# A change to a kernel

A Trainium2 kernel in raw Bass. Each change is traced through the code before it is run; then its result is given, and at the end why.

## The inputs

From the reference program:

~~~python
D_MODEL = 1024
BATCH = 1
SEQ = 1024
DEPTH = 1
PLE_DIM = 256
ATTN_HEADS = 8
ATTN_KV_HEADS = 2
ATTN_HEAD_DIM = 64
ATTN_GROUPS = ATTN_HEADS // ATTN_KV_HEADS
WINDOW = 128
ATTN_BLOCK = 128
ROPE_THETA = 10000.0
DN_HEADS = 4
DN_HEAD_DIM = 128
DN_CONV = 4
DN_CHUNK = 64
D_FF = 4 * D_MODEL
EPS = 1e-6
ATTN_Q = ATTN_HEADS * ATTN_HEAD_DIM
ATTN_KV = ATTN_KV_HEADS * ATTN_HEAD_DIM
DN_W = DN_HEADS * DN_HEAD_DIM
MIX_WIDTH = ATTN_Q + DN_W
SPLIT_SIZES = (ATTN_Q, ATTN_KV, ATTN_KV, DN_W, DN_W, DN_W, DN_W, DN_HEADS, DN_HEADS)
D_IN = sum(SPLIT_SIZES)
CONV_CH = 3 * DN_W
CHUNK = 64
N_META = 16
Q_BLOCK = 128
CONV_W = 256
CONV_K = 3
MLA_HEADS = 8
QK_NOPE = 64
QK_ROPE = 32
QK_HEAD = QK_NOPE + QK_ROPE
V_HEAD = 64
MLA_W = MLA_HEADS * V_HEAD
Q_RANK = 256
KV_RANK = 128
RET_HEADS = 4
RET_HEAD = 64
RET_W = RET_HEADS * RET_HEAD
D_MIX = CONV_W + MLA_W + RET_W
IN_SPLITS = (CONV_W, CONV_W, CONV_W, CONV_W, Q_RANK, KV_RANK, QK_ROPE, MLA_W, RET_W, RET_W, RET_W, RET_W)
def setup_inputs(seed=0):
    out = dict(first_inputs(seed))
    for name, value in second_inputs(seed + 1).items():
        if name != "x":
            out[name + "_2"] = value
    return out
def setup_inputs(seed=0):
    import zlib
    import numpy as np
    out = dict(_drawn_inputs(seed))
    spreads = {}
    factors = {'norm_mix': 3.377,
     'dn_norm': 5.652,
     'sinks': 8.0,
     'norm_mlp': 2.946,
     'norm_ple': 173.474,
     'conv_b_2': 33.397,
     'q_a_norm_2': 8.0,
     'kv_a_norm_2': 8.0,
     'q_norm_2': 8.0,
     'k_norm_2': 8.0,
     'ret_norm_2': 14.861}
    for name, (base, spread) in spreads.items():
        noise = np.random.default_rng([zlib.crc32(name.encode()), seed]).standard_normal(out[name].shape)
        drawn = base * np.exp(spread * noise) if base else spread * noise
        out[name] = __import__('jax').numpy.asarray(drawn.astype(out[name].dtype))
    for name, factor in factors.items():
        out[name] = (out[name] * factor).astype(out[name].dtype)
    return out
~~~

## The kernel

This version passes the check below. Parts that the changes do not touch are left out, as marked.

~~~python
from contextlib import ExitStack
import numpy as np
import concourse.bass as bass
from concourse import mybir
F32 = mybir.dt.float32
F32R = mybir.dt.float32r
ALU = mybir.AluOpType
ACT = mybir.ActivationFunctionType
AX = mybir.AxisListType
EPS = 1e-6
T = 1024
NB = 8
NMETA = 16
# ... lines 14 to 18 left out
    def up(self, *key):
        self.n += self.by
        self.values[key] = self.n
        return self.handle, self.by
    def at(self, *key):
        return self.handle, self.values[key] if self.counted else 0
# ... lines 25 to 31 left out
    def wait_ge(self, handle, value):
        if value > self.seen.get(handle, 0):
            self.seen[handle] = value
            self.engine.wait_ge(handle, value)
# ... lines 36 to 42 left out
    cols, at = {}, 0
# ... lines 44 to 50 left out
    cols, at = {}, 0
# ... lines 52 to 56 left out
    cols, at = {}, 0
# ... lines 58 to 62 left out
    cols, at = {}, 0
# ... lines 64 to 67 left out
def bc(a, shape):
    return a.to_broadcast(shape)
# ... lines 70 to 88 left out
    buffer, before, last, big = [], [], {}, 0
    for i, (name, r0, nk, c0, ncol) in enumerate(panels):
# ... lines 91 to 97 left out
def build(nc, ap, ctx):
    base = 16512
    def at(name, off, shape, dt=F32):
        return nc.alloc_sbuf_tensor_at(name, [128] + list(shape), dt, offset=base + off)
# ... lines 102 to 114 left out
    ident = fixed("ident", [128])
# ... lines 116 to 125 left out
    mx = [fixed(f"mx{i}", [40]) for i in range(2)]
# ... lines 127 to 131 left out
    XH = at("xh", x_at + 1024, [8, T], F32R)
    XL = at("xl", x_at + 33792, [8, T], F32R)
# ... lines 134 to 167 left out
    pe_mx, act_mx, dve_mx, pool_mx = (steps(f"{e}_mixers") for e in ("pe", "act", "dve", "pool"))
    pe_wo, act_wo, dve_wo, pool_wo = (steps(f"{e}_mixed") for e in ("pe", "act", "dve", "pool"))
# ... lines 170 to 204 left out
    def take(w, kind, key, *by):
        ring = rings[kind]
        bank_of[key] = ring[turns.get(kind, 0) % len(ring)]
        turns[kind] = turns.get(kind, 0) + 1
        return take_bank(w, bank_of[key], *by)
    def tile(*key):
        return bank[bank_of[key]] if key in bank_of else bank[0]
    panels = weight_panels()
    buffer, before = weight_buffers(panels)
# ... lines 214 to 216 left out
    def sp_weights(sp, w, upto):
        while turns.get("panel", 0) <= min(upto, len(panels) - 1):
            i = turns.get("panel", 0)
            turns["panel"] = i + 1
            name, r0, nk, c0, ncol = panels[i]
            src = ap[name][r0:r0 + 128 * nk, c0:c0 + ncol].rearrange("(k p) n -> p k n", p=128)
# ... lines 223 to 242 left out
    def pe_dense(pe, w, done, key, i, emptier, x, ready, nk=8, cols=HALVES, tl=0, step=128, behind=None, every=4, kind="dense", order=range(8), place=range(8)):
# ... lines 244 to 260 left out
    def pe_turn(pe, out_in):
        for out, in_ in out_in:
            p = in_.shape[0]
            t = pe.transpose(out, in_, ident[0:p, 0:p])
        return t
# ... lines 266 to 277 left out
    def input_sp(sp, hf, q):
        src = ap["x"][512 * hf:512 * hf + 512, 256 * q:256 * q + 256].rearrange("(b p) d -> p b d", p=128)
# ... lines 280 to 282 left out
        for k, hf in units:
# ... lines 284 to 296 left out
        for n, (k, hf) in enumerate(xunits):
# ... lines 298 to 308 left out
    def input_dve(dve, w):
        w.wait_ge(*ld_vec.at())
        for k, hf in xunits:
            cs = slice(512 * hf, 512 * hf + 512)
# ... lines 313 to 320 left out
        for hf in range(2):
# ... lines 322 to 325 left out
        for hf in range(2):
# ... lines 327 to 333 left out
        for hf in range(2):
            dve.tensor_tensor(dgx[hf][:], id4, bc(rx[:, 4 * hf:4 * hf + 4].unsqueeze(2), [128, 4, 128]), ALU.mult).then_inc(*dve_x.up("diag", hf))
    def stats_pe(pe, w, done, key, acc, ready, emptier, kind="misc"):
# ... lines 337 to 352 left out
    tv = M("tv", 16, [NB, 4, 128])
    tk = M("tk", 48, [NB, 128])
    tav = M("tav", 52, [NB, 128])
    fms1 = [M("fm0", 56, [T]), M("fm1", 60, [T])]
    tq = M("tq", 64, [NB, 512])
# ... lines 358 to 390 left out
        for n, (p, hf) in prep_of.items():
# ... lines 392 to 434 left out
    def delta_pe(pe, w, s, i):
# ... lines 436 to 465 left out
        elif s == "RB":
            p = take(w, "misc", ("RB", i), (dve_mx, ("R32", i)), (dve_mx, ("T32", i)))
            w.wait_ge(*act_mx.at("A", i))
# ... lines 469 to 480 left out
        elif s == "RB64":
            p = take(w, "misc", ("RB64", i), (dve_mx, ("R", i)))
            w.wait_ge(*act_mx.at("A64", i))
# ... lines 484 to 498 left out
        elif s == "S" and i < NB - 1:
            p = take(w, "misc", ("S", i), (dve_mx, ("S", i)))
            w.wait_ge(*act_mx.at("vn", i))
# ... lines 502 to 507 left out
    def delta_act(act, w, s, i):
# ... lines 509 to 523 left out
        elif s == "UR":
# ... lines 525 to 528 left out
            act.activation(Aw[:], tile("UR", i)[:, 0:256].rearrange("p (h s) -> p h s", h=4), ACT.Copy).then_inc(*act_mx.up("A", i))
        elif s == "UR64":
            w.wait_ge(*pe_mx.at("UR64", i))
            w.wait_ge(*pe_mx.at("RB", i))
            act.activation(Aw[:], tile("UR64", i)[:, 0:256].rearrange("p (h s) -> p h s", h=4), ACT.Copy).then_inc(*act_mx.up("A64", i))
        elif s == "kS" and i > 0:
# ... lines 535 to 539 left out
            c.then_inc(*act_mx.up("qs", i))
        elif s == "vn":
# ... lines 542 to 544 left out
            act.activation(vn[:], h4(tile("vn", i)), ACT.Copy).then_inc(*act_mx.up("vn", i))
    def delta_dve(dve, w, s, i):
# ... lines 547 to 556 left out
        elif s == "ms":
            w.wait_ge(*pool_in.at("mt", i))
            w.wait_ge(*dve_in.at("gdiff", i))
            dve.tensor_tensor(Lm[:], Lm[:], bc(C1("ms").unsqueeze(1), [128, 4, 128]), ALU.add).then_inc(*dve_in.up("ms", i))
# ... lines 561 to 588 left out
        elif s == "kS":
            if i == 0:
# ... lines 591 to 593 left out
                dve.tensor_copy(Xs[:], tv[:, i, :, :]).then_inc(*dve_mx.up("X", i))
# ... lines 595 to 610 left out
        elif s == "out":
# ... lines 612 to 615 left out
            else:
                w.wait_ge(*act_mx.at("qs", i))
# ... lines 618 to 620 left out
    def solve_dve(dve, w, j):
# ... lines 622 to 624 left out
        if j < 31:
# ... lines 626 to 628 left out
            dve.tensor_tensor(t, bc(Gb[:, j + 1:32, j:j + 1], [128, n, j]), bc(Gb[:, j:j + 1, 0:j], [128, n, j]), ALU.mult).then_inc(*dve_in.up("row times", j))
# ... lines 630 to 641 left out
    def delta_pool(pool, w, s, i):
        if s == "mix":
            return mix_pool(pool, w, *i)
        if s == "diag":
# ... lines 646 to 648 left out
            pool.tensor_tensor(Dgs[i % 2][:], id4, bc(gcum[:, 4 * i:4 * i + 4].unsqueeze(2), [128, 4, 128]), ALU.mult).then_inc(*pool_in.up("diag", i))
        elif s == "g":
# ... lines 651 to 655 left out
            pool.tensor_tensor(aEs[i % 2][:], Lw[i % 2][:], bc(C1("mt").unsqueeze(1), [128, 4, 128]), ALU.add).then_inc(*pool_in.up("mt", i))
# ... lines 657 to 664 left out
        elif s == "out":
            w.wait_ge(*dve_mx.at("o", i))
            w.wait_ge(*(pe_mx.at("S", i) if i < NB - 1 else pe_in.at("kT", i)))
            pool.tensor_tensor(tkh[:, i, :, :], tv[:, i, :, :], tv[:, i, :, :], ALU.mult).then_inc(*pool_mx.up("osq", i))
    def panel_turn_pe(pe, w, kind, j):
        i = in_panels.index((kind, j))
        if kind in ("k", "q", "v"):
# ... lines 672 to 674 left out
        for hf in range(2):
# ... lines 676 to 682 left out
        for i, (kind, j) in enumerate(in_panels):
# ... lines 684 to 740 left out
        for i, (kind, j) in enumerate(in_panels):
# ... lines 742 to 786 left out
    def project_dve(dve, w):
# ... lines 788 to 796 left out
        for i, (kind, j) in enumerate(in_panels):
# ... lines 798 to 841 left out
            if (kind, j) == ("k", 0):
                aa = ba[:, :, 4:8]
                w.wait_ge(*dve_in.at("turned", "ba", 0, 1))
                dve.tensor_tensor(aa, aa, bc(V("dtb").unsqueeze(1), [128, NB, 4]), ALU.add).then_inc(*dve_in.up("dt"))
# ... lines 846 to 853 left out
            if (kind, j) == ("k", 1):
# ... lines 855 to 859 left out
                dve.tensor_tensor(kdsc[:], p[:, 32:64], gcum[:], ALU.subtract).then_inc(*dve_in.up("kdsc"))
# ... lines 861 to 863 left out
    def rope(eng, w, view, nh, half, cos, sin, tmp, done, key):
# ... lines 865 to 874 left out
        eng.tensor_tensor(a, a, t[0], ALU.subtract).then_inc(*done.up(*key, "a"))
# ... lines 876 to 886 left out
    def project_pool(pool, w):
        pool.memset(fmc[:, 0:3], 0.0).then_inc(*pool_in.up("pad"))
        def key_norm(blocks):
            for b in blocks:
                pool.tensor_tensor(tkh[:, b, :, :], tkh[:, b, :, :], bc(sm["rk"][:, 4 * b:4 * b + 4].unsqueeze(2), [128, 4, 128]), ALU.mult
                                   ).then_inc(*pool_in.up("normed", "k", b))
# ... lines 893 to 900 left out
        for i, (kind, j) in enumerate(in_panels):
# ... lines 902 to 933 left out
    def project_sp(sp, w):
# ... lines 935 to 962 left out
        def inverse(i, tiles, src, sem):
            for q in range(4):
                a = 32 * q
                sp.dma_start(tiles[i % 2][a:a + 32, :, a:a + 32], src[a + 4 * i:a + 4 * i + 4].rearrange("h r s -> r h s")).then_inc(*sem[i % 2].up(i, q))
# ... lines 967 to 978 left out
        for i, (kind, j) in enumerate(in_panels):
# ... lines 980 to 1018 left out
                sp.dma_start(gate_d[g], fms1[(i - 1) % 2][:]).then_inc(*st_gate[g].up())
        w.wait_ge(*pe_mx.at("RB64", NB - 1))
        for g in range(2):
            w.wait_ge(*st_gate[g].at())
            sp.dma_start(zf[g][:], gate_d[g]).then_inc(*ld_zf[g].up())
        w.wait_ge(*pe_mx.at("vn", NB - 1))
        for n in range(2):
            residual_sp(sp, w, n)
# ... lines 1027 to 1032 stand in the diff
    lane_before = {b: lane[n - 1] for lane in lane_blocks for n, b in enumerate(lane) if n}
    lanes = ("even", "odd")
    def score(i, sl, n=256):
        a = 256 * (sl % 2)
        return score_rows[i % 2][:, sl // 2, a:a + n]
    def score_pair(i, c, n):
        return score_rows[i % 2][:, c, 0:512].rearrange("p (u s) -> p u s", u=2)[:, :, 0:n]
    def lane_steps(n):
        return [[("attend", i, s) for s in part] for i in lane_blocks[n] for part in ((0,), (1,), (2,), (3, 4), (5,), (6,), (7,), (8,))]
    def last_panel_steps():
        out = [[("keys", 0, 0)]] + lane_steps(0)[0:3]
        out[3] = out[3] + [("norm", 1, 0)]
        return [steps_ + [("mixed", 4 + t, 0)] for t, steps_ in enumerate(out)]
    def mixer_plan():
# ... lines 1047 to 1049 left out
        for b in range(4):
            slots[2 + b // 2].append(("norm", 1, 2 + b))
            slots[4 + b // 2].append(("mixed", 4 + b, 1))
            slots[6 + b // 2].append(("rope", b, 0))
        ahead = [lane_steps(0)[3:], lane_steps(1)]
        later = [(kind, k, 1) for k in range(4) for kind in ("mixed", "low")]
# ... lines 1056 to 1068 left out
        return sorted(slot, key=lambda step: 0 if step[0] == "norm" else place.get(step[2], 1) if step[0] == "attend" else 1)
    def mix_pe(pe, w, kind, i, s):
        lane = lanes[i % 2]
        if kind == "keys":
            w.wait_ge(*pool_in.at("rope", NB - 1))
            for hf in range(2):
                p = take(w, "dense", ("akT", hf), (act_mx, ("akT", hf)))
# ... lines 1076 to 1082 stand in the diff
            n = 128 * nk
            if s == 0:
                p = take(w, lane, ("aqT", i), (act_mx, ("aqT", i)))
                w.wait_ge(*pool_in.at("q rope", i))
                pe_turn(pe, [(p[:, 128 * c:128 * c + 128], tq[:, i, 128 * c:128 * c + 128]) for c in range(4)]).then_inc(*pe_mx.up("aqT", i))
            elif s in (1, 2):
                w.wait_ge(*act_mx.at("akT", 1))
                w.wait_ge(*act_mx.at("aqT", i))
                for kv in range(2):
                    p = take(w, lane, ("as", i, s, kv), (dve_mx, ("amax", i, s, kv)))
                    for u in range(2):
                        t = pe.matmul(p[:, 256 * u:256 * u + n], qTb[i % 2][64 * kv:64 * kv + 64, 2 * (s - 1) + u, :],
                                      kT[64 * kv:64 * kv + 64, 128 * (i + 1) - n:128 * (i + 1)], start=True, stop=True)
                    t.then_inc(*pe_mx.up("as", i, s, kv))
            elif s in (6, 7):
                w.wait_ge(*act_mx.at("aexp", i))
                for c in (2 * s - 12, 2 * s - 11):
                    p = take(w, lane, ("apT", i, c), (dve_mx if c % 2 else act_mx, ("apT", i, c)))
# ... lines 1101 to 1114 stand in the diff
            norm_act(act, w, i, s)
        elif kind == "keys":
            for hf in range(2):
                w.wait_ge(*pe_mx.at("akT", hf))
                act.activation(kT[:, 512 * hf:512 * hf + 512], tile("akT", hf), ACT.Copy).then_inc(*act_mx.up("akT", hf))
        elif kind == "values":
            for hf in range(2):
                w.wait_ge(*pe_in.at("turn", "av", 0, hf))
                act.activation(tav[:, 4 * hf:4 * hf + 4, :], bank4(tile("turn", "av", 0, hf)), ACT.Copy).then_inc(*act_in.up("turned", "av", 0, hf))
        elif kind == "mixed":
            mixed_act(act, w, (i,), s)
        elif kind == "attend":
            n = 128 if i == 0 else 256
            mm, ng, sk, dn, rc = (mx[i % 2][:, 8 * j:8 * j + 8] for j in range(5))
            if s == 0:
                w.wait_ge(*pe_mx.at("aqT", i))
                if i in lane_before:
                    w.wait_ge(*pe_mx.at("apv", lane_before[i]))
                act.activation(qTb[i % 2][:], tile("aqT", i).rearrange("p (c s) -> p c s", c=4), ACT.Copy).then_inc(*act_mx.up("aqT", i))
            elif s in (3, 4, 5):
                if s == 3:
                    w.wait_ge(*dve_mx.at("asink", i))
                    act.activation(sk, sk, ACT.Exp).then_inc(*act_mx.up("aes", i))
                for sl in {3: (0, 1, 2), 4: (3, 4, 5), 5: (6, 7)}[s]:
                    e = act.activation(score(i, sl, n), score(i, sl, n), ACT.Exp, bias=ng[:, sl:sl + 1], accum_out=dn[:, sl:sl + 1])
                    e.then_inc(*act_mx.up(*(("aexp", i) if sl == 7 else ("aexp", i, sl))))
            elif s in (6, 7):
                c = 2 * s - 12
# ... lines 1143 to 1148 stand in the diff
        elif kind == "mixed":
            mixed_gate(dve, w, i, s)
        elif kind == "low":
            mixed_low(dve, w, i, s)
        elif kind == "attend":
            n = 128 if i == 0 else 256
            mm, ng, sk, dn, rc = (mx[i % 2][:, 8 * j:8 * j + 8] for j in range(5))
            if s in (1, 2):
                w.wait_ge(*ld_c1.at())
                if i in lane_before:
                    w.wait_ge(*pe_mx.at("apv", lane_before[i]))
                for kv in range(2):
                    w.wait_ge(*pe_mx.at("as", i, s, kv))
                    for u in range(2):
                        sl = 2 * (2 * (s - 1) + u) + kv
                        t = dve.tensor_tensor_reduce(score(i, sl, n), tile("as", i, s, kv)[:, 256 * u:256 * u + n], C1("am")[:, 256 - n:256], 0.125,
                                                     V("sinks")[:, sl:sl + 1], ALU.add, ALU.max, mm[:, sl:sl + 1])
                        if u == 1:
                            t.then_inc(*dve_mx.up("amax", i, s, kv))
            elif s == 3:
                w.wait_ge(*dve_mx.at("amax", i, 2, 1))
                dve.tensor_scalar(ng, mm, -1.0, None, ALU.mult).then_inc(*dve_mx.up("aneg", i))
                dve.tensor_tensor(sk, V("sinks"), mm, ALU.subtract).then_inc(*dve_mx.up("asink", i))
            elif s == 5:
                w.wait_ge(*act_mx.at("aexp", i))
                dve.tensor_tensor(dn, dn, sk, ALU.add).then_inc(*dve_mx.up("aden", i))
                w.wait_ge(*dve_mx.at("aden", i))
                dve.reciprocal(rc, dn).then_inc(*dve_mx.up("arc", i))
            elif s in (6, 7):
                c = 2 * s - 11
# ... lines 1179 to 1192 stand in the diff
            w.wait_ge(*dve_mx.at("osum", 4 * h + 3))
            w.wait_ge(*dve_in.at("norm", "q"))
            dve.tensor_tensor(s_, s_, rq, ALU.mult).then_inc(*dve_mx.up("times q", h, 0))
            w.wait_ge(*dve_mx.at("times q", h, 0))
            dve.tensor_tensor(s_, s_, rq, ALU.mult).then_inc(*dve_mx.up("times q", h))
        elif s == 1:
            w.wait_ge(*act_mx.at("norm", h))
# ... lines 1200 to 1202 left out
        else:
            i = 4 * h + s - 2
            od = tv[:, i, :, :]
            w.wait_ge(*dve_mx.at("norm", h))
            w.wait_ge(*pool_mx.at("osq", i))
            dve.tensor_tensor(od, od, bc(sm["sso"][:, 4 * i:4 * i + 4].unsqueeze(2), [128, 4, 128]), ALU.mult).then_inc(*dve_mx.up("normed", i))
    def norm_act(act, w, h, s):
        if s == 0:
            s_ = sm["sso"][:, 16 * h:16 * h + 16]
            w.wait_ge(*dve_mx.at("times q", h))
# ... lines 1213 to 1223 stand in the diff
            w.wait_ge(*(ld_zf[k - 4].at() if k < 6 else pool_in.at("gain", k - 4)))
            if hf:
                w.wait_ge(*pool_wo.at("low", k, 0))
# ... lines 1227 to 1241 stand in the diff
        if kind == "mixed" and k >= 4:
            cs = slice(512 * hf, 512 * hf + 512)
            w.wait_ge(*act_wo.at("high", k, hf))
            pool.tensor_tensor(XL[:, k, cs], gat[k % 4][:], XH[:, k, cs].bitcast(F32), ALU.subtract).then_inc(*pool_wo.up("low", k, hf))
    hT = M("hT", 0, [8, T])
    h1_d = nc.dram_tensor("h1_d", (8, 128, T), F32).ap()
    yc_d = nc.dram_tensor("yc_d", (128, 2 * T), F32).ap()
    ro_d = nc.dram_tensor("ro_d", (128, 256 * NB), F32).ap()
    q_d = nc.dram_tensor("q_d", (NB, 128, 768), F32).ap()
    k_d = nc.dram_tensor("k_d", (NB + 1, 128, 768), F32).ap()
# ... lines 1252 to 1258 stand in the diff
    def residual_sp(sp, w, n):
        if n >= 2:
            w.wait_ge(*pe_wo.at("res", n - 2, 1))
        sp.dma_start(xr[n % 2][:], ap["x"][:, 128 * n:128 * n + 128].rearrange("(b p) d -> p b d", p=128)).then_inc(*ld_xr[n % 2].up(n))
    def wo_pe(pe, w):
        for t, (n, c0) in enumerate(wd_tiles):
            if c0 == 0:
                w.wait_ge(*ld_xr[n % 2].at(n))
                for hf in range(2):
                    p = take(w, "misc", ("res", n, hf), (act_wo, ("res", n, hf)))
                    pe_turn(pe, [(p[:, 128 * j:128 * j + 128], xr[n % 2][:, 4 * hf + j, :]) for j in range(4)]).then_inc(*pe_wo.up("res", n, hf))
            pe_dense(pe, w, pe_wo, ("wd", n), WD0 + n // 2, dve_wo, XD, lambda k, c: [pool_wo.at("low", 4 + k, c // 512)], nk=4, tl=128 * (n % 2), step=256,
                     cols=((c0, c0 + 512),), behind=each(wd_slots[2 * t:2 * t + 2], lambda *step: mix_pe(pe, w, *step)), every=2, kind="half")
# ... lines 1272 to 1279 stand in the diff
                act_split(act, w, wd_split[t])
            if c0 == 0:
                if n < 4:
                    w.wait_ge(*dve_mx.at("osum", 2 * n + 1))
                else:
                    w.wait_ge(*pe_wo.at("mixed", 7, n // 6))
                for hf in range(2):
                    w.wait_ge(*pe_wo.at("res", n, hf))
                    act.activation(hT[:, n, 512 * hf:512 * hf + 512], tile("res", n, hf), ACT.Copy).then_inc(*act_wo.up("res", n, hf))
# ... lines 1289 to 1307 left out
    def wo_square(act, w, n, c0):
        i = 2 * n + c0 // 512
        w.wait_ge(*dve_wo.at("ev", "wo", n, c0))
        if i >= 4:
            w.wait_ge(*pool_wo.at("sum", i - 4))
        act.activation(sqn[i % 4][:], hT[:, n, c0:c0 + 512], ACT.Square).then_inc(*act_wo.up("square", i))
    def joined(dve, w, name, n, c0, ready):
        d = hT[:, n, c0:c0 + 512]
        w.wait_ge(*pe_wo.at(name, n, c0))
        w.wait_ge(*ready)
        dve.tensor_tensor(d, d, tile(name, n, c0), ALU.add).then_inc(*dve_wo.up("ev", name, n, c0))
# ... lines 1319 to 1339 left out
    def wo_pool(pool, w):
# ... lines 1341 to 1343 left out
        w.wait_ge(*pe_wo.at("wo", 0, 512))
# ... lines 1345 to 1396 left out
    def difference_pool(pool, w, j):
        for c0 in (512, 0):
            w.wait_ge(*dve_wo.at("ev", "wo", 2 * j, c0))
        pool.tensor_tensor(opR[5][:, j], hT[:, 2 * j, 512:1024], hT[:, 2 * j, 0:512], ALU.subtract).then_inc(*pool_ml.up("difference", j))
    def x_high(act, w, i, j):
        n, half = {1: (2 * j, 0), 2: (2 * j + 1, 0), 3: (2 * j + 1, 512)}[i]
        act.activation(opH[i][:, j], hT[:, n, half:half + 512], ACT.Copy, scale=V("g_mlp")[:, n:n + 1]).then_inc(*act_ml.up("x high", i, j))
    def x_low(dve, w, i, j):
        w.wait_ge(*act_ml.at("x high", i, j))
# ... lines 1406 to 1413 left out
    def even_high(act, w, j):
        w.wait_ge(*pool_wo.at("low", 7, 1))
        w.wait_ge(*dve_wo.at("ev", "wo", 2 * j, 0))
# ... lines 1417 to 1419 left out
        act.activation(d, d, ACT.Copy, scale=V("g_mlp")[:, 2 * j:2 * j + 1]).then_inc(*act_ml.up("t1", j))
        w.wait_ge(*act_ml.at("t1", j))
        act.activation(opH[5][:, j], d, ACT.Copy).then_inc(*act_ml.up("x high", 5, j))
    def odd_high(act, w, j):
        w.wait_ge(*dve_wo.at("ev", "wo", 2 * j + 1, 512))
        w.wait_ge(*dve_wo.at("ev", "wo", 2 * j + 1, 0))
# ... lines 1426 to 1429 left out
    def second_high(act, w, j):
        w.wait_ge(*dve_ml.at("t2", j))
        act.activation(opH[6][:, j], opR[6][:, j], ACT.Copy).then_inc(*act_ml.up("x high", 6, j))
    def odd_low(dve, w, j):
        b = 2 * j + 1
        w.wait_ge(*dve_wo.at("ev", "wo", b, 512))
        w.wait_ge(*act_ml.at("t1", j))
        dve.scalar_tensor_tensor(opR[6][:, j], hT[:, b, 512:1024], V("g_mlp")[:, b:b + 1], opR[5][:, j], ALU.mult, ALU.subtract).then_inc(*dve_ml.up("t2", j))
# ... lines 1438 to 1441 left out
    def late_sum(dve, w, i, j):
        n = 2 * j if i == 7 else 2 * j + 1
        w.wait_ge(*pe_wo.end())
        w.wait_ge(*dve_ml.at("t2", j))
        dve.scalar_tensor_tensor(opR[i][:, j], hT[:, n, 0:512], V("g_mlp")[:, n:n + 1], opR[6][:, j], ALU.mult, ALU.subtract).then_inc(*dve_ml.up("t late", i, j))
    def late_high(act, w, i):
        w.wait_ge(*dve_ml.at("t late", i, 3))
        act.activation(opH[i][:], opR[i][:], ACT.Copy).then_inc(*act_ml.up("x high", i))
    def late_low(dve, w, i):
        if i == 6:
            w.wait_ge(*dve_ml.at("t late", 7, 3))
            w.wait_ge(*dve_ml.at("t late", 4, 3))
            w.wait_ge(*act_ml.at("x high", 6, 3))
        else:
            w.wait_ge(*act_ml.at("x high", i))
        dve.tensor_tensor(opL[i][:], opR[i][:], plain(opH[i]), ALU.subtract).then_inc(*dve_ml.up("x low", i))
    def up_high(act, w, q, i):
# ... lines 1459 to 1464 left out
        elif i == 5:
            w.wait_ge(*pe_wo.at("wo", 5, 0))
        elif i in (2, 3):
            w.wait_ge(*pe_wo.end())
        elif i in (7, 6):
# ... lines 1470 to 1473 left out
        act.activation(wsH[i][:], up_raw(q, i), ACT.Copy).then_inc(*act_ml.up("w high", q, i))
    def up_low(dve, w, q, i):
        if q >= NP:
            return
        w.wait_ge(*act_ml.at("w high", q, i))
        dve.tensor_tensor(wsL[i][:], up_raw(q, i), plain(wsH[i]), ALU.subtract).then_inc(*dve_ml.up("w low", q, i))
# ... lines 1480 to 1504 left out
    def normed_act(act, w, x, g, ks, ready, done, off=0, halves=(0, 512)):
        for k in ks:
            for c0 in halves:
                w.wait_ge(*ready(k, c0))
                act.activation(x[0][:, k, c0 + off:c0 + off + 512], hT[:, k, c0:c0 + 512], ACT.Copy, scale=g[:, k:k + 1]).then_inc(*done.up("high", k, c0))
    def normed_dve(dve, w, x, g, ks, ready, act_done, done, off=0, halves=(0, 512)):
        for k in ks:
            for c0 in halves:
                dh, dl = (t[:, k, c0 + off:c0 + off + 512] for t in x)
                w.wait_ge(*act_done.at("high", k, c0))
                w.wait_ge(*ready(k, c0))
                dve.scalar_tensor_tensor(dl, hT[:, k, c0:c0 + 512], g[:, k:k + 1], dh.bitcast(F32), ALU.mult, ALU.subtract).then_inc(*done.up("low", k, c0))
# ... lines 1517 to 1612 left out
    def up_relu(dve, w, q, c, src):
# ... lines 1614 to 1622 left out
        dve.scalar_tensor_tensor(buf(c, q), src, 0.0, RST[:, up_half[c]], ALU.max, ALU.mult).then_inc(*dve_ml.up("r", q, c))
# ... lines 1624 to 1773 left out
    def up_sp(sp, w):
        w.wait_ge(*dve_wo.at("ev", "wo", 1, 512))
        for f in range(2):
            up_load(sp, 1, f)
        for n in range(8):
            for c0 in (512, 0):
                w.wait_ge(*dve_wo.at("ev", "wo", n, c0))
            sp.dma_start(hm_d[n], hT[:, n, :]).then_inc(*st_h.up(n))
            if n == 4:
                w.wait_ge(*dve_w.at(29))
                up_load(sp, 0, 0)
                w.wait_ge(*pe_wo.at("wo", 5, 0))
# ... lines 1786 to 1816 left out
    def down_load(sp, w, g, n, i):
        if n == "a":
            u, dh = quarter_a[i]
            src = ap["w_down"][1024 * g:1024 * g + 1024, 512 * dh:512 * dh + 512].rearrange("(j u p) n -> u p j n", u=2, p=128)[u]
            sp.dma_start(slotR[n, i][:], src).then_inc(*ld_a[i].up(g))
# ... lines 1822 to 1859 left out
    def down_pe(pe, w):
        for s, (g, i, z) in enumerate(down_steps):
            h, xh = ring["a", s % 2], ring["b", s % 2]
            l, xl = slot["a", i], slot["b", i]
            for n in range(4):
# ... lines 1865 to 1872 left out
                for j in range(4):
                    cs = slice(128 * n, 128 * n + 128)
# ... lines 1875 to 1922 left out
    def down_read(dve, w, s, n):
# ... lines 1924 to 1927 left out
        d, src = Q2[:, n] if c == "q" else quarter(c, n), bank[4 * z + n]
# ... lines 1929 to 2064 left out
        for hf in range(2):
# ... lines 2066 to 2068 left out
        for hf in range(2):
            w.wait_ge(*pe_pl.at("p", k, hf))
            act.activation(pH[:, k, 512 * hf:512 * hf + 512], tile("p", k, hf), ACT.Copy).then_inc(*act_pl.up("p high", k, hf))
    def split_p_dve(dve, w, k):
        for hf in range(2):
            cs = slice(512 * hf, 512 * hf + 512)
# ... lines 2075 to 2083 left out
    def output_squares_act(act, w, n):
        for hf in range(2):
            src = hT[:, n, 512 * hf:512 * hf + 512]
# ... lines 2087 to 2090 left out
        for hf in range(2):
# ... lines 2092 to 2100 left out
    def ple_pe(pe, w):
        def gate(n, behind=None):
# ... lines 2103 to 2118 left out
    def ple_act(act, w):
        def gate(n):
# ... lines 2121 to 2162 left out
    def ple_dve(dve, w):
        dve.tensor_tensor(gg[:], V("g_fin"), V("g_ln2"), ALU.mult).then_inc(*dve_pl.up("gg"))
        def gate(n):
# ... lines 2166 to 2185 left out
            dve.tensor_tensor(gts[i % 4][:], tile("gate", n, c0), RST[:, c0:c0 + 512], ALU.mult).then_inc(*dve_pl.up("ev", "gate", n, c0))
# ... lines 2187 to 2256 left out
        return ALL2 if kind in with_meta else REAL2
# ... lines 2258 to 2267 left out
        kind, j = (rows + convs)[n - 3]
        if kind in ("cx", "cb", "cz"):
# ... lines 2270 to 2273 left out
    def scaled_dve(dve, w, key, cols, dst, off, pe_done, done, before=()):
# ... lines 2275 to 2285 left out
        for hf in range(2):
# ... lines 2287 to 2315 left out
        for which, dst in (("RST", RST), ("R1", R1)):
# ... lines 2317 to 2360 left out
    def ret_pe(pe, w, what, i, to=0):
# ... lines 2362 to 2396 left out
    def ret_act(act, w, what, i, to=0):
# ... lines 2398 to 2409 left out
    def ret_dve(dve, w, what, i, to=0):
# ... lines 2411 to 2449 left out
    def ret_pool(pool, w, what, i, to=0):
# ... lines 2451 to 2469 left out
        for n, (kind, j) in enumerate(rows):
# ... lines 2471 to 2475 left out
        for n, (kind, j) in enumerate(convs):
            pe_dense(pe, w, pe_i2, (kind, j), IN20 + 8 + n, dve_i2, XX2, u2, cols=cols2(kind), behind=ret)
    def project2_act(act, w):
        ret = each(ret_steps, lambda *s: ret_act(act, w, *s))
        def turned(kind, j):
            dst = {"rq": ro, "rk": rk, "rv": rv, "rz": trz}[kind]
# ... lines 2482 to 2485 left out
        for n, (kind, j) in enumerate(rows):
# ... lines 2487 to 2494 left out
        for n, (kind, j) in enumerate(convs):
# ... lines 2496 to 2512 left out
        for n, (kind, j) in enumerate(rows):
# ... lines 2514 to 2528 left out
        for n, (kind, j) in enumerate(convs):
# ... lines 2530 to 2564 left out
        for n, (kind, j) in enumerate(convs):
# ... lines 2566 to 2623 left out
        return ALL2 if (kind, j) in (("c", 2), ("kr", 0)) else REAL2
    def slots(at_, i):
        return mst[:, at_ + 8 * (i % 4):at_ + 8 * (i % 4) + 8]
    def latent_pe(pe, w):
        def behind(half):
            k = [0]
            def call():
                if half == 0 and k[0] == 1:
                    p = take(w, "misc", ("sumkv",), (act_la, ("sumkv meta",)))
                    w.wait_ge(*pool_la.at("fsq", 2))
                    for x in range(NB + 1):
                        n, cs = key_block(x)
# ... lines 2636 to 2651 left out
        for n, (kind, j) in enumerate(lat_panels):
# ... lines 2653 to 2657 left out
            if (kind, j) == ("c", 2):
                p = take(w, "misc", ("sumq",), (act_la, ("sumq",)))
                w.wait_ge(*pool_la.at("fsq", 1))
                for b in range(NB):
                    cs = slice(NMETA + 128 * b, NMETA + 128 * b + 128)
# ... lines 2663 to 2672 left out
        for n, (kind, j) in enumerate(lat_panels):
# ... lines 2674 to 2707 left out
    def latent_dve(dve, w):
# ... lines 2709 to 2711 left out
        for n, (kind, j) in enumerate(lat_panels):
# ... lines 2713 to 2726 left out
            dst, off = {"c": (fcq[min(j, 2)], 0), "kr": (fkr, 0), "mz": (zf2[:, j, :], -NMETA)}[kind]
# ... lines 2728 to 2744 left out
    def latent_pool(pool, w):
# ... lines 2746 to 2762 left out
        for n, bs in ((128, slice(0, NB)), (NMETA, slice(NB, NB + 1))):
            src = kr[0:n, bs, :]
# ... lines 2765 to 2794 left out
    def heads_pe(pe, w, m, s):
        if m < NB and s == 0:
            cs = slice(128 * m, 128 * m + 128)
# ... lines 2798 to 2806 left out
        elif m >= NB and s == 0:
# ... lines 2808 to 2811 left out
            for u in range(2):
                for n, (xh, wt) in enumerate(((ckH, ukH), (ckL, ukH), (ckH, ukL))):
                    t = pe.matmul(ps2[u][0:key_block(bb)[0]], xh[:, key_block(bb)[1]], wt[:, 512 * u:512 * u + 512], start=(n == 0), stop=(n == 2))
                t.then_inc(*pe_la.up("kv", bb, u))
    def heads_act(act, w, m, s):
# ... lines 2817 to 2832 left out
        else:
# ... lines 2834 to 2836 left out
            if s == 0:
                w.wait_ge(*dve_la.at("mkv meta"))
                for u in range(2):
                    p4 = tile("kv", bb, u)[0:n].rearrange("p (h w d) -> p h w d", h=4, w=2)
                    v4 = p4[:, :, 1, :].rearrange("p (g e) d -> p g e d", e=2)
                    w.wait_ge(*pe_la.at("kv", bb, u))
# ... lines 2843 to 2850 left out
    def heads_dve(dve, w, m, s):
        t3 = qk[m % 5][:].rearrange("p (h d) -> p h d", h=8)
        if m < NB:
# ... lines 2854 to 2857 left out
            elif s == 2:
# ... lines 2859 to 2861 left out
                dve.tensor_tensor(t3, t3, bc(st8.unsqueeze(2), [128, 8, 96]), ALU.mult).then_inc(*dve_la.up("q normed", m))
                w.wait_ge(*dve_la.at("q normed", m))
                dve.tensor_tensor(t3[:, :, 64:96], t3[:, :, 64:96], bc(V("qn")[:, 64:96].unsqueeze(1), [128, 8, 32]), ALU.mult).then_inc(*dve_la.up("q gain", m))
        else:
# ... lines 2866 to 2873 left out
            elif s == 2:
# ... lines 2875 to 2880 left out
                dve.tensor_tensor(kt[:, :, 0:64], kt[:, :, 0:64], bc(ss.unsqueeze(2), [n, 8, 64]), ALU.mult).then_inc(*dve_la.up("k normed", bb))
# ... lines 2882 to 2890 left out
    def heads_sp(sp, w, m):
# ... lines 2892 to 2894 left out
        else:
            n = key_block(m - NB)[0]
            w.wait_ge(*dve_la.at("k normed", m - NB))
# ... lines 2898 to 2930 left out
    def prepare_pe(pe, w, h, what, t):
# ... lines 2932 to 2937 left out
        elif what == "qT":
# ... lines 2939 to 2941 left out
            pe_turn(pe, [(p[0:104, 128 * j:128 * j + 128], qhd[r][:, 4 * t + j, :]) for j in range(4)]).then_inc(*pe_at.up("qT", h, t))
# ... lines 2943 to 2951 left out
        elif what == "turn":
            p = take(w, "max", ("nm", h), (dve_at, ("shift", h)))
            w.wait_ge(*dve_at.at("maxima", h))
            pe_turn(pe, [(p[0:104, 0:128], nms[r][:])]).then_inc(*pe_at.up("nm", h))
    def prepare_act(act, w, h, what, t):
        r = h % 2
        if what == "kT":
            cs = key_tile(t)[0]
# ... lines 2960 to 2962 left out
            act.activation(kh[r][0:96, cs], tile("kT", h, t)[0:96, 0:cs.stop - cs.start], ACT.Copy, scale=V("knf")[0:96]).then_inc(*act_at.up("kh", h, t))
# ... lines 2964 to 2968 left out
    def prepare_dve(dve, w, h, what, t):
        r = h % 2
        if what == "kT":
            cs = key_tile(t)[0]
            w.wait_ge(*act_at.at("kh", h, t))
            dve.scalar_tensor_tensor(kl[r][0:96, cs], tile("kT", h, t)[0:96, 0:cs.stop - cs.start], V("knf")[0:96], kh[r][0:96, cs].bitcast(F32),
                                     ALU.mult, ALU.subtract).then_inc(*dve_at.up("kl", h, t))
        elif what == "qT":
            cs = slice(512 * t, 512 * t + 512)
            w.wait_ge(*act_at.at("qh", h, t))
            dve.scalar_tensor_tensor(ql[r][0:96, cs], tile("qT", h, t)[0:96], V("qnf")[0:96], qh[r][0:96, cs].bitcast(F32),
                                     ALU.mult, ALU.subtract).then_inc(*dve_at.up("ql", h, t))
# ... lines 2981 to 3004 left out
    def y_turn_pe(pe, w, k, hf):
        p = take(w, "max", ("y", k, hf), (dve_ou, ("low", k, 512 * hf)))
        w.wait_ge(*ld_y.end())
        pe_turn(pe, [(p[:, 128 * j:128 * j + 128], rb[:, 4 * hf + j, 128 * (k - 6):128 * (k - 6) + 128]) for j in range(4)]).then_inc(*pe_ou.up("y", k, hf))
    def y_high_act(act, w, k, hf):
        cs = slice(512 * hf, 512 * hf + 512)
# ... lines 3011 to 3014 left out
        act.activation(XH[:, y_place[k], cs], tile("y", k, hf) if k > 5 else y_of(k)[:, cs], ACT.Copy).then_inc(*act_ou.up("high", k, 512 * hf))
    def y_low_dve(dve, w, k, hf):
        cs = slice(512 * hf, 512 * hf + 512)
        w.wait_ge(*act_ou.at("high", k, 512 * hf))
# ... lines 3019 to 3118 left out
    def output_pe(pe, w):
        def turn(n, hf):
            w.wait_ge(*dve_ou.at("ev", "final", n, 512 * hf))
            p = take(w, "misc", ("out", n, hf), (act_ou, ("out", n, hf)))
            pe_turn(pe, [(p[:, 128 * m:128 * m + 128], hr[n % 3][:, 512 * hf + 128 * m:512 * hf + 128 * m + 128]) for m in range(4)]).then_inc(*pe_ou.up("out", n, hf))
# ... lines 3124 to 3168 left out
    def sp_program(sp):
        w = Waits(sp)
        turns.clear()
        sp.dma_start(ident[:], ap["ident"]).then_inc(*ld_id.up())
# ... lines 3173 to 3218 left out
        for m in range(n_items):
            heads_sp(sp, w, m)
            if m == 14:
                w.wait_ge(*pe_la.at("kv", NB, 1))
# ... lines 3223 to 3300 left out
def shape_constants():
# ... lines 3302 to 3340 left out
    put(c2, c2cols, "g128", np.exp(128.0 * lg[(i // 64)[:, None] + 2 * np.arange(2)[None, :]]).astype(f))
    put(c2, c2cols, "qd", np.exp(lg[None, :] * (i[:, None] + 1.0)).astype(f))
    m = np.zeros((128, 4), f)
    m[0:NMETA] = np.exp(lg[None, :] * (NMETA - 1.0 - i[0:NMETA, None])) * 0.125
    put(c2, c2cols, "mkvd", m)
    chunk = np.concatenate([np.full(NMETA, -1), np.arange(T) // 64])
    c16 = np.arange(16)[:, None]
    kaug = np.concatenate([np.ones((8, T2), f), np.where(chunk[None, :] > c16, f(-2.0 ** 100), f(0.0))]).astype(f)
    qaug = (np.arange(T)[None, :] // 64 == c16).astype(f)
    qaug = np.concatenate([(np.arange(T)[None, :] // 128 == np.arange(8)[:, None]).astype(f), qaug])
    return {"ident": np.eye(128, dtype=f), "c1": c1, "c2": c2, "c3": c3, "kaug": kaug, "qaug": qaug}
def pack_small(a):
    cols, n = layout_vec()
    parts = {}
    def feat(v, k):
        return v.reshape(k, 128).T
    def rows(v):
        return np.broadcast_to(v.reshape(1, -1), (128, v.size))
    for name, key in (("g_mix", "norm_mix"), ("g_mlp", "norm_mlp"), ("g_ple", "norm_ple"), ("g_fin", "norm_final"), ("g_ln2", "ln_w_2")):
        parts[name] = feat(a[key].reshape(-1), 8)
    parts["conv"] = a["conv_w"][0].reshape(4, 12, 128).transpose(2, 1, 0).reshape(128, 48)
    parts["conv2"] = a["conv_w_2"][0].reshape(3, 2, 128).transpose(2, 1, 0).reshape(128, 6)
    parts["convb2"] = feat(a["conv_b_2"].reshape(-1), 2)
    parts["gqa"] = feat(a["q_a_norm_2"].reshape(-1), 2)
    parts["gkv"] = feat(a["kv_a_norm_2"].reshape(-1), 1)
    parts["dnnf"] = feat(a["dn_norm"].reshape(-1), 1)
    for name, key in (("qnf", "q_norm_2"), ("knf", "k_norm_2")):
        g = np.ones((128, 1), np.float32)
        g[0:64, 0] = a[key].reshape(-1)[0:64]
# ... lines 3370 to 3372 left out
    parts["sinks"] = rows(a["sinks"].reshape(-1)[order])
    for name, key in (("alog", "a_log"), ("dtb", "dt_bias"), ("qn", "q_norm_2"), ("kn", "k_norm_2"), ("rn", "ret_norm_2")):
        parts[name] = rows(a[key].reshape(-1))
    out = np.concatenate([parts[name] for name in cols], 1)
    return np.ascontiguousarray(out)
WEIGHTS = {"w_in": "w_in", "w_o": "w_o", "w_up": "w_up", "w_down": "w_down", "w_ple_gate": "w_ple_gate",
           "w_ple_proj": "w_ple_proj", "w_in_2": "w_in_2", "w_out_2": "w_out_2", "w_uq": "w_uq_2", "w_ukv": "w_ukv_2"}
def lay_out(inputs):
    a = {k: np.asarray(v) for k, v in inputs.items()}
# ... lines 3382 to 3387 stand in the diff
        on_pe, on_act, on_dve, on_pool, on_sp = build(nc, ap, ctx)
        block = ctx.enter_context(nc.Block())
        @block.sync
        def _(e):
            on_sp(e)
        @block.tensor
        def _(e):
# ... lines 3395 to 3404 left out
def kernel(**inputs):
    import concourse.bacc as bacc
    from concourse.bass_utils import run_bass_kernel_spmd
    arrays = lay_out(inputs)
    nc = bacc.Bacc("TRN2", target_bir_lowering=False, num_devices=1)
    ap = {n: nc.dram_tensor(n, a.shape, mybir.dt.from_np(a.dtype), kind="ExternalInput").ap() for n, a in arrays.items()}
    ap["out"] = nc.dram_tensor("out", (1, T, T), F32, kind="ExternalOutput").ap()
    program(nc, ap)
    r = run_bass_kernel_spmd(nc, [arrays], core_ids=[0])
    return r.results[0]["out"]
~~~

## The check

Each version is built for the chip and then run in the instruction-level simulator with its race detector on. The run must end, and the outputs must be finite and agree with the reference within bounds. A version can fail by a data race, a semaphore race, a deadlock, NaN or inf, wrong values, a read of memory that it has not written, or a refusal by the build. The simulator fills memory that was never written with NaN and refuses most reads of bytes that still belong to an earlier tile.

## Change 1, to the kernel above

~~~diff
--- before.py
+++ after.py
@@ -1027,6 +1027,7 @@
     kT = tk[:].rearrange("p b d -> p (b d)")
     qTb = [M(f"qTb{i}", (42, 38)[i], [4, 128]) for i in range(2)]
     score_rows = [at("sc0", x_at + 1024, [4, T]), at("sc1", x_at + 33792, [4, T])]
+    XA = XH[:, 0:4, :], XL[:, 0:4, :]
     zf = [M("zf0", 84, [T]), M("zf1", 88, [T]), fms1[0], fms1[1]]
     gat = [M(f"gat{i}", kb, [512]) for i, kb in enumerate((32, 36, 40, 34))]
     lane_blocks = ((4, 6, 0, 2), (5, 7, 1, 3))
@@ -1076,7 +1077,7 @@
                 pe_turn(pe, [(p[:, 128 * j:128 * j + 128], tk[:, 4 * hf + j, :]) for j in range(4)]).then_inc(*pe_mx.up("akT", hf))
         elif kind == "values":
             panel_turn_pe(pe, w, "av", 0)
-        elif kind == "mixed":
+        elif kind == "mixed" and i >= 4:
             mixed_pe(pe, w, (i,), s)
         elif kind == "attend":
             nk = 1 if i == 0 else 2
@@ -1101,14 +1102,21 @@
                     pe_turn(pe, [(p[:, 256 * u + 128 * x:256 * u + 128 * x + 128], score(i, 2 * c + u)[:, 128 * x:128 * x + 128])
                                  for u in range(2) for x in range(nk)]).then_inc(*pe_mx.up("apT", i, c))
             elif s == 8:
+                p = take(w, lane, ("arT", i), (act_mx, ("arT", i)))
+                w.wait_ge(*dve_mx.at("arc", i))
+                rc = mx[i % 2][:, 32:40]
+                for sl in range(8):
+                    a = 64 * (sl % 2)
+                    t = pe.matmul(p[a:a + 64, 128 * (sl // 2):128 * (sl // 2) + 128], bc(rc[:, sl:sl + 1], [128, 64]), ident[:], start=True, stop=True)
+                t.then_inc(*pe_mx.up("arT", i))
                 p = take(w, lane, ("apv", i), (dve_mx, ("aout", i)))
                 w.wait_ge(*dve_mx.at("apT", i, 3))
                 w.wait_ge(*act_mx.at("apT", i, 2))
                 w.wait_ge(*act_in.at("turned", "av", 0, 1))
-                for sl in range(8):
-                    for x in range(nk):
-                        t = pe.matmul(p[:, 64 * sl:64 * sl + 64], score(i, sl)[:, 128 * x:128 * x + 128],
-                                      tav[:, i - nk + 1 + x, 64 * (sl % 2):64 * (sl % 2) + 64], start=(x == 0), stop=(x == nk - 1))
+                for x in range(nk):
+                    for kv in range(2):
+                        t = pe.matmul(p[64 * kv:64 * kv + 64, :], tav[:, i - nk + 1 + x, 64 * kv:64 * kv + 64],
+                                      score_rows[i % 2][:, :, 256 * kv + 128 * x:256 * kv + 128 * x + 128], start=(x == 0), stop=(x == nk - 1))
                 t.then_inc(*pe_mx.up("apv", i))
     def mix_act(act, w, kind, i, s):
         if kind == "norm":
@@ -1143,6 +1151,9 @@
                 w.wait_ge(*pe_mx.at("apT", i, c))
                 act.activation(score_pair(i, c, n), tile("apT", i, c).rearrange("p (u s) -> p u s", u=2)[:, :, 0:n], ACT.Copy
                                ).then_inc(*act_mx.up("apT", i, c))
+            elif s == 8:
+                w.wait_ge(*pe_mx.at("arT", i))
+                act.activation(tq[:, i, :], tile("arT", i), ACT.Copy).then_inc(*act_mx.up("arT", i))
     def mix_dve(dve, w, kind, i, s):
         if kind == "norm":
             norm_dve(dve, w, i, s)
@@ -1179,14 +1190,9 @@
                 w.wait_ge(*pe_mx.at("apT", i, c))
                 dve.tensor_copy(score_pair(i, c, n), tile("apT", i, c).rearrange("p (u s) -> p u s", u=2)[:, :, 0:n]).then_inc(*dve_mx.up("apT", i, c))
             elif s == 8:
-                dst = tq[:, i, :].rearrange("p (u g d) -> p g u d", u=2, g=4)
-                src = tile("apv", i).rearrange("p (g u d) -> p g u d", u=2, g=4)
                 w.wait_ge(*pe_mx.at("apv", i))
-                w.wait_ge(*dve_mx.at("arc", i))
-                for u in range(2):
-                    t = dve.tensor_tensor(dst[:, :, u, :], src[:, :, u, :],
-                                          bc(rc.rearrange("p (g u) -> p g u", u=2)[:, :, u].unsqueeze(2), [128, 4, 64]), ALU.mult)
-                t.then_inc(*dve_mx.up("aout", i))
+                w.wait_ge(*act_mx.at("arT", i))
+                dve.tensor_tensor(tq[:, i, :], tq[:, i, :], tile("apv", i), ALU.mult).then_inc(*dve_mx.up("aout", i))
     def norm_dve(dve, w, h, s):
         s_, rq = (t[:, 16 * h:16 * h + 16] for t in (sm["sso"], rq_))
         if s == 0:
@@ -1213,11 +1219,12 @@
             act.activation(s_, s_, ACT.Sqrt, scale=1.0 / 128, bias=eps[:, 0:1]).then_inc(*act_mx.up("norm", h))
     def mixed_pe(pe, w, ks, hf):
         for k in ks:
-            p = take(w, "misc", ("mixed", k, hf), (dve_wo, ("low" if k < 4 else "gate", k, hf)))
+            p = take(w, "misc", ("mixed", k, hf), (dve_wo, ("gate", k, hf)))
             for b in range(4 * hf, 4 * hf + 4):
-                w.wait_ge(*dve_mx.at("aout" if k < 4 else "normed", b))
-            pe_turn(pe, [(p[:, 128 * j:128 * j + 128], tq[:, 4 * hf + j, 128 * k:128 * k + 128] if k < 4 else tv[:, 4 * hf + j, k - 4, :])
-                         for j in range(4)]).then_inc(*pe_wo.up("mixed", k, hf))
+                w.wait_ge(*dve_mx.at("normed", b))
+            pe_turn(pe, [(p[:, 128 * j:128 * j + 128], tv[:, 4 * hf + j, k - 4, :]) for j in range(4)]).then_inc(*pe_wo.up("mixed", k, hf))
+    def attended(k, hf):
+        return tq[:, 4 * hf:4 * hf + 4, 128 * k:128 * k + 128]
     def mixed_gate(dve, w, k, hf):
         if k >= 4:
             w.wait_ge(*pe_wo.at("mixed", k, hf))
@@ -1227,15 +1234,22 @@
             dve.tensor_tensor(gat[k % 4][:], tile("mixed", k, hf), zf[k - 4][:, 512 * hf:512 * hf + 512], ALU.mult).then_inc(*dve_wo.up("gate", k, hf))
     def mixed_act(act, w, ks, hf):
         for k in ks:
+            d = XH[:, k, 512 * hf:512 * hf + 512]
             if k < 4:
-                w.wait_ge(*pe_wo.at("mixed", k, hf))
+                for b in range(4 * hf, 4 * hf + 4):
+                    w.wait_ge(*dve_mx.at("aout", b))
+                if hf == 0:
+                    for b in (6, 7, 2, 3):
+                        w.wait_ge(*pe_mx.at("apv", b))
+                act.activation(d.rearrange("p (b s) -> p b s", b=4), attended(k, hf), ACT.Copy).then_inc(*act_wo.up("high", k, hf))
             else:
                 w.wait_ge(*dve_wo.at("gate", k, hf))
-            act.activation(XH[:, k, 512 * hf:512 * hf + 512], tile("mixed", k, hf) if k < 4 else gat[k % 4][:], ACT.Copy).then_inc(*act_wo.up("high", k, hf))
+                act.activation(d, gat[k % 4][:], ACT.Copy).then_inc(*act_wo.up("high", k, hf))
     def mixed_low(dve, w, k, hf):
         cs = slice(512 * hf, 512 * hf + 512)
         w.wait_ge(*act_wo.at("high", k, hf))
-        dve.tensor_tensor(XL[:, k, cs], tile("mixed", k, hf), XH[:, k, cs].bitcast(F32), ALU.subtract).then_inc(*dve_wo.up("low", k, hf))
+        l, h = (t[:, k, cs].rearrange("p (b s) -> p b s", b=4) for t in XA)
+        dve.tensor_tensor(l, attended(k, hf), h.bitcast(F32), ALU.subtract).then_inc(*dve_wo.up("low", k, hf))
     def mix_pool(pool, w, kind, k, hf):
         if kind == "rope":
             query_rope_pool(pool, w, k)
@@ -1252,7 +1266,7 @@
     xr = [M(f"xr{i}", kb, [NB, 128]) for i, kb in enumerate((80, 44))]
     sqn = [M(f"sqn{i}", 88 + 2 * i, [512]) for i in range(4)]
     accn = M("accn", 96, [T])
-    XD, XA = (XH[:, 4:8, :], XL[:, 4:8, :]), (XH[:, 0:4, :], XL[:, 0:4, :])
+    XD = XH[:, 4:8, :], XL[:, 4:8, :]
     wd_tiles = [(n, c0) for c0 in (0, 512) for n in range(4)] + [(n, c0) for n in range(4, 8) for c0 in (0, 512)]
     wo_tiles = [(n, c0) for c0 in (512, 0) for n in range(2)] + [(n, c0) for n in range(2, 8) for c0 in (512, 0)]
     wd_split = {0: WD0 + 1, 6: WD0 + 2, 8: WD0 + 3, 12: WO0}
@@ -1272,8 +1286,6 @@
         for t, (n, c0) in enumerate(wo_tiles):
             pe_dense(pe, w, pe_wo, ("wo", n), WO0 + n // 2, dve_wo, XA, lambda k, c: [dve_wo.at("low", k, c // 512)], nk=4, tl=128 * (n % 2), step=256,
                      cols=((c0, c0 + 512),))
-            if t == 0:
-                mixed_pe(pe, w, range(4), 0)
     def wo_act(act, w):
         for t, (n, c0) in enumerate(wd_tiles):
             if t in wd_split:
@@ -3382,6 +3394,9 @@
     arrays = {"x": a["x"][0], "p": a["p"][0, 0], "meta": a["meta_tokens_2"], "vec": pack_small(a), **shape_constants()}
     for name, key in WEIGHTS.items():
         arrays[name] = a[key][0]
+    w_o = arrays["w_o"]
+    heads_paired = w_o[0:512].reshape(2, 4, 64, T).transpose(1, 0, 2, 3).reshape(512, T)
+    arrays["w_o"] = np.concatenate([heads_paired, w_o[512:]], 0)
     return {k: np.ascontiguousarray(v) for k, v in arrays.items()}
 def program(nc, ap):
     with ExitStack() as ctx:
~~~

### Trace

**Step 1. The hunks in order.**
- `XA` is defined earlier, as `XH[:, 0:4, :], XL[:, 0:4, :]`.
- `mix_pe` runs "mixed" only for `i >= 4`.
- PE `s == 8`: a new lane bank `arT` gets eight matmuls of broadcast `rc` against `ident`. `apv` becomes 2·nk matmuls writing partitions 64·kv onward.
- ACT `s == 8`: copies `arT` to `tq[:, i, :]`.
- DVE `s == 8`: one in-place multiply of `tq[:, i, :]` by `apv`.
- `mixed_pe`, `mixed_act` and `mixed_low`: attention rows come straight from `tq`, through `attended`.
- `XD` stays in place; `mixed_pe(range(4), 0)` leaves `wo_pe`.
- `lay_out`: rows 0 to 511 of `w_o` are permuted.

**Step 2. arT values and legality.** Out is lhsT.T @ rhs. Here lhsT[p, m] = rc[p, sl] and rhs is the identity, so out[m, n] = rc[n, sl]. For sl=0 the target is p[0:64, 0:128]; for sl=3, p[64:128, 128:256]; for sl=7, p[64:128, 384:512]. All eight tile one 2 KiB bank. Start partitions 0 and 64 are legal column tiles. The stationary operand has step 0 in its free dim, while dim 0 still steps a row. Each matmul has `start=True`; a later one clears written-bits of its quadrants but not data, and nothing accumulates here. The values survive.

**Step 3. apv accumulation.** With nk=2 the order is (x0,kv0) start, (x0,kv1) start, (x1,kv0) add, (x1,kv1) add. Does the second start clear the first group's bits? PSUM zero regions are bank × quadrants written: kv0 covers quadrants 0 and 1, kv1 covers 2 and 3. The groups are independent. For i=0, nk=1, each matmul starts and stops, and `tav` index 0-1+1+0 = 0 is in range.

**Step 4. apv operands.** `score(i, sl)` lies at row sl//2, column 256·(sl%2). The transposed block x sits at 256u+128x, with keys on partitions. The moving slice `[:, :, 256*kv+128*x : +128]` is [128,4,128], or 512 columns, all written by the four `apT` copies. PE waits for DVE's c=3, which in its queue follows c=1, and ACT's c=2, which follows c=0. For i=0 only x=0 is read, columns 0:128 of each half, and these are written. Result: p[64kv+d, 128c+q] for slot 2c+kv, the same place as its reciprocal in `arT`.

**Step 5. Head order against w_o.** Formerly `dst` was (u g d), so head 4u+g took rows 64(4u+g)+d. Now row 128c+64kv+d holds g=c, u=kv. `reshape(2,4,64,T).transpose(1,0,2,3)` gives order (g,u,d). Slot 3 has g=1, u=1: source head 5, rows 320 to 383, moves to rows 192 to 255 = 128+64. These agree. The remaining 512 rows stay.

**Step 6. rc lifetime.** PE reads `mx[i%2][:, 32:40]` after `dve_mx.at("arc", i)`. May the next block of the lane overwrite it first? DVE's next `s in (1, 2)` waits for `pe_mx.at("apv", lane_before[i])`, and apv follows arT on PE, whose matmuls complete in program order. The next reciprocal is later on DVE. The removed DVE wait on `arc` loses nothing, as DVE no longer reads it.

**Step 7. tq overwrite.** `tq[:, i, :]` was read by the aqT transposes, earlier on PE than arT. ACT waits for `pe_mx.at("arT", i)`, so the write is ordered after them and after pool's rope, on which PE had waited. DVE then waits for both `apv` and `act_mx.at("arT", i)` before reading. Only one DVE input is in PSUM.

**Step 8. Banks and deadlock.** `take` for arT names `(act_mx, ("arT", i))`, and that increment exists in ACT `s == 8`. The apv take follows. Even with a one-bank ring, PE would need only ACT's copy, which depends on PE's arT and on no later PE work. The apT pair in one step already mixes an ACT release and a DVE release this way. Lines 1047 to 1068, which place the steps, are only partly printed. Could ACT stand at ("mixed", 0, 1), waiting for aout 7, with arT 7 queued behind it? In the old version PE issued mixed from the same plan after aout, so apv 7's step already had to precede it. Likely no cycle forms.

**Step 9. Writing XH and XL over the scores.** sc0 starts at XH's offset and sc1 at XL's. Scores occupy only columns 0:512 of each 1024-column row. hf=1 writes columns 512:1024, so no score is hit. Old projection readers of those columns precede apv 7 on PE, and ACT waits for aout 4 to 7. hf=0 writes columns 0:512: ACT waits for aout 0 to 3 and apv 6, 7, 2, 3, the last of both lanes included. `mixed_low` writes XL only after `act_wo.at("high", k, hf)`, which carries those waits on. Thus sc1's last PE reader, apv 3, is covered.

**Step 10. Shapes of the direct copy.** `attended(k, hf)` is [128,4,128] over blocks 4hf to 4hf+3, and the destination is rearranged to b=4, s=128. Token order 128b+q matches. The high part keeps its F32R tile, and the difference uses its F32 bitcast, as before. `tq` is visible to DVE because the high wait follows every aout in question.

**Step 11. Removed PE work.** Formerly wo(1,512) on PE followed the hf=0 transposes of `tq`. Now wo(0,512) and wo(1,512) need only `low(k,1)`. `up_sp` waits for `dve_wo.at("ev", "wo", 1, 512)` before `up_load(sp, 1, f)`. If that buffer lay in 64 to 80 KiB, the load would be safe only if DVE's low(k,0) precedes that ev in its queue. Both the load target and lines 1319 to 1339 are left out, so this cannot be closed or turned into a fault. The printed wo(·,0) tiles do wait for low(k,0), so anything behind them is safe.

**Step 12. Other waits on removed names.** Printed uses of `pe_wo.at("mixed", ...)` are k=7 in `wo_act` and k≥4 in `mixed_gate`, all still incremented. In `mix_pe`, k<4 falls through without matching "attend". For k≥4 the bank release is still "gate". hT rows 0 to 3 cover 0 to 16 KiB, away from `tq`. No printed wait lost its increment.

**Step 13. Weighing.** The layout, quadrants, reciprocals and weight permutation agree. The riskiest new access is ACT's hf=0 write over the score rows, closed by `w.wait_ge(*pe_mx.at("apv", b))` for 6, 7, 2, 3. What remains is a possible race on `tq` with an early load, through unseen lines. The forecast is a pass.

Verdict before the run: it passes the check (chance of passing: 79 in 100).

### Result

The version read memory that it had not written, or went out of bounds.

~~~text
RuntimeError: Attempt to read data for sbuf tensor xl_78 (id: 35) accessed memory that's potentially conflicting with
  - sc1_137 (line 101, 
~~~

## Trying a fix

The message says that a read through `xl_78` touched bytes that belong to `sc1_137`; the text is cut after `(line 101, `. The change defines `XA` as `XH[:, 0:4, :], XL[:, 0:4, :]`, high part first, but `mixed_low` unpacks `l, h = (... for t in XA)`. So `l` is the XH slice and `h` the XL slice: the subtraction reads XL and writes over XH. For hf=1, columns 512:1024 lie outside the scores, so stale XL data would be read unrefused. For hf=0, columns 0:512 of rows 0 to 3 last held sc1's scores, hence the refusal. Step 10 took the operands as unchanged. The repair must read XH and write XL. Swapping the names there suits; reversing `XA` would upset `pe_dense`. The printed unpacking `dh, dl` in `normed_dve` has the right order.

~~~diff
--- before.py
+++ after.py
@@ -1249,5 +1249,5 @@
         cs = slice(512 * hf, 512 * hf + 512)
         w.wait_ge(*act_wo.at("high", k, hf))
-        l, h = (t[:, k, cs].rearrange("p (b s) -> p b s", b=4) for t in XA)
+        h, l = (t[:, k, cs].rearrange("p (b s) -> p b s", b=4) for t in XA)
         dve.tensor_tensor(l, attended(k, hf), h.bitcast(F32), ALU.subtract).then_inc(*dve_wo.up("low", k, hf))
     def mix_pool(pool, w, kind, k, hf):
~~~

The subtraction now takes `attended(k, hf)` minus the high part just written by ACT, and fills XL before `pe_dense` reads it behind `low`. The existing apv waits reach it through `high`, so sc1's readers are finished. No count, bank or byte of space changes. The remaining risk is an early `up_load` over `tq`, which rests on left-out lines, or another fault hidden until now. A pass is likely. Chance of passing: 88 in 100.

The patched version passed the check.

The run confirms that the swap was the fault and that the patch cures it. The patched version was not run on a chip. It gives up nothing of the change and adds no wait. The try's "reversing `XA` would upset `pe_dense`" is likely rather than shown, since the body of `pe_dense` is left out. The message does not show which half was refused, so the try's account of hf=1 and hf=0 is read from the code and not reported by the run.

## Why change 1 failed

Position alone decides which buffer a name unpacked from a tuple denotes, by the code itself, and the checker refuses most reads of bytes that still belong to another tile, this one included. Before the change, `mixed_low` named `XL[:, k, cs]` and `XH[:, k, cs]` outright. A chip would be harmed too: by the code, XH would receive attention minus stale bytes, XL would never get the low part, and the `wo` tiles are handed both through `XA`. That outcome was not run.

The trace in hindsight. Step 10 went wrong: "The high part keeps its F32R tile, and the difference uses its F32 bitcast, as before." The false half is the second: the changed line bitcasts the XL slice. The step checked the shapes and took the names `h` and `l` at their word, without unpacking `XA`. Step 1 had written the order down, "`XH[:, 0:4, :], XL[:, 0:4, :]`", and the changed line printed `l, h`; setting the two side by side shows the swap. A comparison with the removed line would also have shown it.

Step 9 repeated the assumption: "`mixed_low` writes XL only after `act_wo.at("high", k, hf)`". As written, it wrote XH and read XL. Step 9 also had the overlap of sc1 with XL in hand, but tested it only for writes. Step 13 went wrong in turn: it called ACT's hf=0 write over the score rows the riskiest new access and left only a race on `tq` open, while the faulty access was DVE's read of XL in `mixed_low`.

Step 11's possible race on `tq` was left open; the patched version keeps those lines and passed the race check.

To carry over. When a change replaces named buffers by names unpacked from a tuple, write out which buffer each name receives, then compare the instruction's read and write targets with those of the removed line.
